# A change to a kernel

A Trainium2 kernel in raw Bass for eight cores. Each change is traced through the code before it is run; then its result is given, and at the end why.

## The inputs

From the reference program:

~~~python
D_MODEL = 1024
BATCH = 16
SEQ = 256
DEPTH = 2
DEC_BATCH = 8
DEC_SEQ = 2048
PAST_LEN = 256
EPS = 1e-6
NEG_INF = -1e30
GRID_W = 64
N_A_LAYERS = (DEPTH + 1) // 2
N_C_LAYERS = DEPTH // 2
H_A = 4
DK_A = 128
DV_A = 128
A_KEY = H_A * DK_A
A_WIDTH = H_A * DV_A
HGRN_CHUNK = 32
H_B = 8
DH_B = 64
B_WIDTH = H_B * DH_B
NA_KH = 8
NA_KW = 16
NA_COL_BLOCK = 16
NA_BAND = NA_COL_BLOCK + NA_KW
NA_N_COL_BLOCKS = GRID_W // NA_COL_BLOCK
CTX_Q_BLOCK = 128
EVEN_SPLITS = (A_KEY, A_KEY, A_KEY, A_WIDTH, A_WIDTH, B_WIDTH, B_WIDTH, B_WIDTH, B_WIDTH)
EVEN_IN = 3 * A_KEY + 2 * A_WIDTH + 4 * B_WIDTH
W_C = 1024
H_C = 8
BW_C = W_C // H_C
CONV_W = 4
RG_C = 8.0
def setup_inputs(seed: int = 0) -> dict:
    key = jax.random.key(seed)
    ks = jax.random.split(key, 24)
    def nrm(k, shape, s):
        return jax.random.normal(k, shape, jnp.float32) * s
    x_prompt = nrm(ks[0], (BATCH, SEQ, D_MODEL), 1.0)
    x_sample = nrm(ks[1], (DEC_BATCH, DEC_SEQ, D_MODEL), 1.0)
    state_hgrn = nrm(ks[2], (DEC_BATCH, N_A_LAYERS, 2, H_A, DK_A, DV_A), 0.5)
    cache_na_k = nrm(ks[3], (DEC_BATCH, N_A_LAYERS, H_B, PAST_LEN, DH_B), 1.0)
    cache_na_v = nrm(ks[4], (DEC_BATCH, N_A_LAYERS, H_B, PAST_LEN, DH_B), 1.0)
    state_rglru = nrm(ks[5], (DEC_BATCH, N_C_LAYERS, 2, W_C), 0.5)
    c = nrm(ks[6], (DEC_BATCH, D_MODEL), 1.0)
    c_ctx = nrm(ks[7], (D_MODEL,), 1.0)
    norm_gain = 1.0 + nrm(ks[8], (DEPTH, D_MODEL), 0.02)
    w_mod = nrm(ks[9], (DEPTH, D_MODEL, 3 * D_MODEL), D_MODEL ** -0.5)
    b_mod = nrm(ks[10], (DEPTH, 3 * D_MODEL), 0.02)
    w_in_even = nrm(ks[11], (N_A_LAYERS, D_MODEL, EVEN_IN), D_MODEL ** -0.5)
    w_out_even = nrm(ks[12], (N_A_LAYERS, A_WIDTH + B_WIDTH, D_MODEL), (A_WIDTH + B_WIDTH) ** -0.5)
    hgrn_lb_logits = nrm(ks[13], (2, N_A_LAYERS + 1, A_KEY), 0.5)
    hgrn_out_gain = 1.0 + nrm(ks[14], (N_A_LAYERS, H_A, DV_A), 0.02)
    na_rel_bias = nrm(ks[15], (N_A_LAYERS, H_B, 2 * NA_KH - 1, 2 * NA_KW - 1), 0.1)
    w_in_odd = nrm(ks[16], (N_C_LAYERS, D_MODEL, 2 * W_C), D_MODEL ** -0.5)
    w_out_odd = nrm(ks[17], (N_C_LAYERS, W_C, D_MODEL), W_C ** -0.5)
    conv_w = nrm(ks[18], (N_C_LAYERS, CONV_W, W_C), CONV_W ** -0.5)
    conv_b = nrm(ks[19], (N_C_LAYERS, W_C), 0.02)
    rg_gate_w = nrm(ks[20], (N_C_LAYERS, 2, 2, H_C, BW_C, BW_C), BW_C ** -0.5)
    rg_gate_b = nrm(ks[21], (N_C_LAYERS, 2, 2, W_C), 0.02)
    a_pow = jax.random.uniform(ks[22], (N_C_LAYERS, 2, W_C), jnp.float32, 0.9, 0.999)
    a_base = a_pow ** (1.0 / RG_C)
    rg_lambda = jnp.log(a_base) - jnp.log1p(-a_base)
    final_gain = 1.0 + nrm(ks[23], (D_MODEL,), 0.02)
    return {'x_prompt': x_prompt, 'x_sample': x_sample, 'state_hgrn': state_hgrn,
            'cache_na_k': cache_na_k, 'cache_na_v': cache_na_v, 'state_rglru': state_rglru,
            'c': c, 'c_ctx': c_ctx, 'norm_gain': norm_gain, 'w_mod': w_mod, 'b_mod': b_mod,
            'w_in_even': w_in_even, 'w_out_even': w_out_even, 'hgrn_lb_logits': hgrn_lb_logits,
            'hgrn_out_gain': hgrn_out_gain, 'na_rel_bias': na_rel_bias,
            'w_in_odd': w_in_odd, 'w_out_odd': w_out_odd, 'conv_w': conv_w, 'conv_b': conv_b,
            'rg_gate_w': rg_gate_w, 'rg_gate_b': rg_gate_b, 'rg_lambda': rg_lambda,
            'final_gain': final_gain}
~~~

## The kernel

This version passes the check below. Parts that the changes do not touch are left out, as marked.

~~~python
import numpy as np
import concourse.bass as bass
import concourse.mybir as mybir
from concourse.bass_utils import run_bass_kernel_spmd
F32 = mybir.dt.float32
BF16 = mybir.dt.bfloat16
AF = mybir.ActivationFunctionType
ALU = mybir.AluOpType
EPS = 1e-6
class Sig:
    def __init__(self, nc, name, book, whole):
        self.sem = nc.alloc_semaphore(name=name)
# ... lines 13 to 15 left out
    def up(self, key, by=1):
        self.n += by
        self.book[key] = self.n
        return self.sem, by
    def at(self, key):
        return self.sem, self.book[key] if self.whole else 1
# ... lines 22 to 31 left out
    def wait_ge(self, sem, value):
        k = id(sem)
        if self.seen.get(k, 0) < value:
            self.e.wait_ge(sem, value)
            self.seen[k] = value
# ... lines 37 to 42 left out
    def f32(self, n):
        n = (n + 1) // 2 * 2
        assert self.off + n <= self.n, (self.name, self.off, n, self.n)
        v = self.t[:, self.off:self.off + n]
        self.off += n
        return v
    def bf16(self, n):
        m = (n + 3) // 4 * 2
        assert self.off + m <= self.n, (self.name, self.off, m, self.n)
        v = self.t[:, self.off:self.off + m].bitcast(BF16)
        self.off += m
        return v[:, 0:n]
    def reset(self):
        self.off = 0
V_COND, V_NG, V_BMOD, V_LBL, V_OG, V_CW, V_CB, V_GB, V_LAM, V_SRG, NV = 0, 16, 32, 80, 96, 100, 132, 140, 172, 188, 204
SEQS = [(0, 2048, 0, [(0, 2048, -1)]), (2048, 512, 1, [(0, 256, 0), (256, 256, 1)])]
BANDS = [0, 8, 24, 32]
def build_once(book, whole):
    nc = bass.Bass("TRN2", target_bir_lowering=False)
    sg = Signals(nc, book, whole)
    def din(name, shape):
        return nc.dram_tensor(name, list(shape), F32, kind="ExternalInput").ap()
    def dout(name, shape):
        return nc.dram_tensor(name, list(shape), F32, kind="ExternalOutput").ap()
# ... lines 67 to 76 left out
    w_out_e = din("w_out_e", [1024, 1024])
    w_in_o = din("w_in_o", [1024, 2048])
    w_out_o = din("w_out_o", [1024, 1024])
# ... lines 80 to 84 left out
    o_rg = dout("o_rg", [2, 2, 1024])
    xres = nc.dram_tensor("xres", [2560, 1024], F32, kind="Internal").ap()
    gscr = nc.dram_tensor("gscr", [2, 128, 2048], F32, kind="Internal").ap()
    psum = nc.alloc_psum_tensor("psum", [128, 4096], F32).ap()
    banks = [psum[:, 512 * i:512 * (i + 1)] for i in range(8)]
    PA = Arena(nc, "persist", 25700)
    LA = Arena(nc, "phase", 27400)
# ... lines 92 to 96 left out
    ident_f, ones_f, masks = cst[:, 0:128], cst[:, 128:256], cst[:, 256:512].rearrange("p (d t) -> p d t", d=2)
    ident_b = PA.bf16(128)
# ... lines 99 to 111 left out
    rgfin = PA.f32(32).rearrange("p (s d c) -> p s d c", s=2, d=2)
# ... lines 113 to 123 left out
    plan = [("pre",)]
# ... lines 125 to 146 left out
    def lay(ph):
        LA.reset()
        L = NS()
        kind = ph[0]
        if kind == "pre":
            L.raw = [LA.f32(2048).rearrange("p (k n) -> p k n", k=4) for _ in range(4)]
# ... lines 153 to 160 left out
            L.xn = [LA.bf16(1024) for _ in range(8)]
            L.stats = LA.f32(40)
        if kind == "hgrn":
# ... lines 164 to 178 left out
            L.gs = [LA.bf16(512) for _ in range(5)]
            L.sq = LA.f32(512)
            L.rs = [LA.f32(512) for _ in range(2)]
            L.t1 = LA.f32(512)
            L.AB = [[LA.f32(64).rearrange("p (a n) -> p a n", a=2) for _ in range(2)] for _ in range(2)]
# ... lines 184 to 195 stand in the diff
            L.KcT = [LA.bf16(256) for _ in range(2)]
            L.Vc = [LA.bf16(512).rearrange("p (c h m) -> p c h m", c=2, h=2) for _ in range(2)]
            L.rd = LA.f32(512)
# ... lines 199 to 216 stand in the diff
    lays = [lay(ph) for ph in plan]
    def hg_units(h):
        return [(1, h, 0), (0, h, 1), (0, h, 0)]
    def hg_nb(u):
# ... lines 221 to 233 left out
    def hg_place(si, d, n):
        N = 32 if si == 0 else 8
# ... lines 236 to 301 left out
    def at_step(hp, *k):
        return 13 * hp + AT_KINDS.index(k)
# ... lines 304 to 318 left out
    def at_extra():
# ... lines 320 to 324 left out
        for hp in range(4):
# ... lines 326 to 330 left out
            else:
                N = [("N", w, i) for w in range(2) for i in range(4)]
# ... lines 333 to 356 left out
    def at_o(hh, a, j):
        return grid(banks[4 + hh])[:, 4 * (a % 2):4 * (a % 2) + 4, 16 * j:16 * j + 16]
    def rg_turn(c, d, b, gt):
        return 25 * c + (10 * d + 2 * b + gt if gt is not None else 20 + b)
    def rg_s(L, c, d):
        return L.a[(2 * c + 2) % 3] if d == 0 else L.u[(c + 1) % 2][1]
# ... lines 363 to 369 left out
    def out_turned(k):
        return banks[4 + k // 2].bitcast(BF16)[:, 512 * (k % 2):512 * (k % 2 + 1)]
    RG_BLOCKS = [slice(512 * b, 512 * (b + 1)) for b in range(5)]
    def pe_program(pe):
        q = Once(pe)
        def mm8(out, w, c0, n, rhs_of, last):
            for k in range(8):
                ins = pe.matmul(out, lhsT=w[:, k, c0:c0 + n], rhs=rhs_of(k), start=k == 0, stop=k == 7)
            ins.then_inc(*last)
        def turn_tile(p, i, L):
            q.wait_ge(*sg["xn"].at((p, i)))
            if i >= 4 and i % 4 == 0:
# ... lines 382 to 388 stand in the diff
                w = L.wm[cb % 2]
                q.wait_ge(*sg["silub"].at(0))
                q.wait_ge(*sg["wm_dve"].at((l, cb)))
                q.wait_ge(*sg["wm_act"].at((l, cb)))
                if cb < 4:
                    for jj in range(4):
# ... lines 395 to 397 left out
                        for k in range(8):
                            ins = pe.matmul(banks[2 + j % 2][:, 0:2], lhsT=w[:, k, jj * 128:(jj + 1) * 128], rhs=L.silub[:, k, :], start=k == 0, stop=k == 7)
                        ins.then_inc(*sg["mod_mm"].up((l, j)))
                else:
                    q.wait_ge(*sg["screp"].at(0))
                    for c in range(2):
                        if (l, cb) > (0, 4):
                            q.wait_ge(*sg["gate_bc"].at((l, 4, c) if cb == 5 else (0, 5, c)))
                        for k in range(8):
                            ins = pe.matmul(banks[c], lhsT=L.screp[:, k, c, :], rhs=w[:, k, :], start=k == 0, stop=k == 7)
# ... lines 408 to 507 left out
        def attn(p, L):
# ... lines 509 to 539 left out
            def S(n):
                hp, kind, i = AT_STEPS[n]
                QT, KT = L.QT[hp % 2], L.KT[hp % 2]
# ... lines 543 to 545 left out
                q.wait_ge(*sg["at_taken_dve"].at(("Q", hp, {"P": 4, "C": i, "R": i // 2}[kind])))
                if kind == "C":
                    q.wait_ge(*sg["at_taken_dve"].at(("KC", hp)))
                    for c in range(2):
                        for hh in range(2):
                            hs = slice(64 * hh, 64 * hh + 64)
                            ins = pe.matmul(banks[2 * hh + c], lhsT=L.KcT[hp % 2][hs, 128 * c:128 * (c + 1)], rhs=QT[hs, 512 * i:512 * (i + 1)], start=True, stop=True, tile_position=(64 * hh, 0))
                            if c == 1:
                                ins.then_inc(*sg["at_s"].up((n, hh)))
                elif kind == "P":
                    q.wait_ge(*sg["at_taken_dve"].at(("K", hp, 4)))
                    for seg in range(2):
                        for c in range(2):
                            for hh in range(2):
                                hs, t0, k0 = slice(64 * hh, 64 * hh + 64), 2048 + 256 * seg, 4096 + 256 * seg + 128 * c
                                ins = pe.matmul(banks[2 * hh + seg][:, 256 * c:256 * (c + 1)], lhsT=KT[hs, k0:k0 + 128], rhs=QT[hs, t0:t0 + 256], start=True, stop=True, tile_position=(64 * hh, 0))
                                if seg == 1 and c == 1:
                                    ins.then_inc(*sg["at_s"].up((n, hh)))
                else:
                    for ci, ch in enumerate(at_chunks(i)):
                        q.wait_ge(*sg["at_taken_dve"].at(("K", hp, ch // 2)))
                        for j in range(4):
                            for hh in range(2):
# ... lines 569 to 572 left out
                                if ch == at_chunks(i)[-1] and j == 3:
                                    ins.then_inc(*sg["at_s"].up((n, hh)))
            def PV(n):
# ... lines 576 to 584 left out
                for hh in range(2):
# ... lines 586 to 589 left out
                    if kind == "C":
                        for c in range(2):
                            ins = pe.matmul(banks[4 + hh], lhsT=L.Vc[hp % 2][:, c, hh, :], rhs=P[:, 512 * c:512 * (c + 1)], start=c == 0, stop=False)
                    elif kind == "P":
                        for seg in range(2):
                            for c in range(2):
                                ins = pe.matmul(banks[4 + hh][:, 256 * seg:256 * (seg + 1)], lhsT=L.Vp[:, 2 * seg + c, hh, :], rhs=P[:, 512 * seg + 256 * c:512 * seg + 256 * (c + 1)], start=c == 0, stop=c == 1)
# ... lines 597 to 604 left out
            for n in range(52):
                S(n)
                for x in AT_X[n][0]:
                    X(x)
                if n >= 1:
                    PV(n - 1)
                for x in AT_X[n][1]:
# ... lines 612 to 617 stand in the diff
                    if i >= 2:
                        q.wait_ge(*sg["out_res"].at((p, i - 2, half)))
                    for k in range(8):
                        q.wait_ge(*sg["woutg"].at((p, c, k)))
                        ins = pe.matmul(banks[2 * (i % 2) + half], lhsT=yT_all[:, k, 128 * i:128 * (i + 1)], rhs=L.woutg[c][:, k, 512 * half:512 * (half + 1)], start=k == 0, stop=k == 7)
# ... lines 623 to 628 left out
        def rg(p, L):
            turns = []
            def turn(done):
# ... lines 632 to 635 left out
                return banks[5 + n % 3]
            def xb(c, b):
# ... lines 638 to 641 left out
                mm8(banks[b], wslot["rg", c], 256 * (c // 2 % 2), 128, lambda k: hT_all[:, k, RG_BLOCKS[b]], sg["rg_xmm"].up((c, b)))
            def gates(c, d, b):
                q.wait_ge(*sg["rg_xcb"].at((c, b // 4)))
# ... lines 645 to 663 left out
        for p, ph in enumerate(plan):
# ... lines 665 to 667 left out
    def act_program(act):
        q = Once(act)
        def rms(p, i, xt, junk, ssq):
            act.activation(out=junk, in_=xt, func=AF.Square, accum_out=ssq).then_inc(*sg["ssq"].up((p, i)))
            q.wait_ge(*sg["ssq"].at((p, i)))
            act.activation(out=ssq, in_=ssq, func=AF.Sqrt, scale=1.0 / 1024, bias=EPS).then_inc(*sg["rms"].up((p, i)))
        def turned(p, l, g):
            q.wait_ge(*sg["xnT"].at((p, 4 * g + 3)))
# ... lines 676 to 699 left out
        def hgrn(p, L):
# ... lines 701 to 717 left out
            def Lf(u):
                n = 8 * hg_nb(u)
                before = hg_before(u, 1)
                for d in (1, 0):
# ... lines 722 to 727 left out
                    act.activation(out=dst, in_=halves(L.th[d][:, 0:64 * n], n), func=AF.Ln, scale=nhoml[:, d, u[1]:u[1] + 1],
                                   bias=fbias[:, d, u[1]:u[1] + 1]).then_inc(*sg["hg_ln"].up((u, d)))
# ... lines 730 to 752 left out
            def KV(si, h, d, g):
                if d == 1 and g == (3 if si == 0 else 0) and h >= 1:
                    q.wait_ge(*sg["hg_o"].at((si, h - 1, 3 if si == 0 else 0, 1)))
                for n in hg_blocks(d, g):
                    j = hg_place(si, d, n)
                    if not hg_starts(si, j):
                        if j == 0:
                            q.wait_ge(*sg["hg_Sx"].at((h, d)))
                            src = L.Sx[d]
                        else:
                            q.wait_ge(*sg["hg_N"].at((si, h, d, j - 1)))
                            src = L.N[d][(j - 1) % 2]
# ... lines 765 to 782 left out
            def S(si, h, g):
# ... lines 784 to 792 left out
                act.activation(out=L.rs[m % 2], in_=hg_bank("S", si, h, g), func=AF.Ln, scale=1.0 / 128, bias=EPS).then_inc(*sg["hg_taken_act"].up(("S", si, h, g)))
# ... lines 794 to 799 left out
        def attn(p, L):
            def X(x):
                if x[0] == "G":
                    hp, b = x[1:]
                    if hp >= 2:
                        q.wait_ge(*sg["at_y"].at(5 * (hp - 2) + 4))
                    q.wait_ge(*sg["at_x"].at(x))
                    act.activation(out=L.gs[hp % 2][:, 512 * b:512 * (b + 1)], in_=at_xbank(x), func=AF.Silu).then_inc(*sg["at_taken_act"].up(x))
# ... lines 808 to 820 left out
                elif x[0] == "N":
# ... lines 822 to 825 left out
                    act.activation(out=L.stage[n % 2], in_=at_xbank(x), func=AF.Copy).then_inc(*sg["at_taken_act"].up(x))
            def E(n, hh):
# ... lines 828 to 830 left out
                if kind == "R":
                    w = 256 * len(at_chunks(i))
                    q.wait_ge(*sg["at_add"].at((n, hh)))
                    act.activation(out=L.P[hh][n % 2][:, 0:w], in_=L.sb[hh][:, 0:w], func=AF.Exp).then_inc(*sg["at_p"].up((n, hh)))
                else:
                    q.wait_ge(*sg["at_s"].at((n, hh)))
                    act.activation(out=L.P[hh][n % 2], in_=psum[:, 1024 * hh:1024 * (hh + 1)], func=AF.Exp).then_inc(*sg["at_p"].up((n, hh)))
            def D(n):
# ... lines 839 to 842 left out
                for hh in range(2):
                    q.wait_ge(*sg["at_pv"].at((n, hh)))
                    act.activation(out=rd[64 * hh:64 * hh + 64, :], in_=banks[4 + hh][64 - 64 * hh:128 - 64 * hh, :], func=AF.Ln).then_inc(*sg["at_ln"].up((m, hh)))
# ... lines 846 to 849 left out
            for n in range(52):
# ... lines 851 to 853 left out
                E(n, 1)
                if n >= 1 and at_last(n - 1):
                    D(n - 1)
                for x in AT_X[n][1]:
# ... lines 858 to 863 stand in the diff
                if l == 0 and i >= 5 and i % 4 == 1:
                    turned(p, 1, i // 4 - 1)
            if l == 0:
                turned(p, 1, 4)
        def rg(p, L):
            def tap(c):
                xc = L.xc[c % 2]
                for s_, cols in ((0, slice(0, 2048)), (1, slice(2048, 2560))):
                    for b in (range(4) if s_ == 0 else (4,)):
                        q.wait_ge(*sg["rg_xmm"].at((c, b)))
                    if c >= 2:
                        q.wait_ge(*sg["rg_v"].at((c - 2, 1)))
                        q.wait_ge(*sg["rg_xcb"].at((c - 2, s_)))
                    act.activation(out=xc[:, cols], in_=psum[:, cols], func=AF.Identity, scale=cw[:, 2, c:c + 1],
                                   bias=vt[:, V_CB + c:V_CB + c + 1]).then_inc(*sg["rg_tap"].up((c, s_)))
            def tanh(c, d):
                a, u = L.a[(2 * c + d) % 3], L.u[c % 2][d]
                if 2 * c + d >= 3:
                    before = 2 * c + d - 3
                    q.wait_ge(*sg["rg_scan"].at((before // 2, before % 2)))
                if c >= 1:
                    q.wait_ge(*sg["rg_mul"].at((c - 1, d)))
                if c >= 2 and d == 0:
                    q.wait_ge(*sg["rg_y"].at(c - 2))
                for b in range(5):
                    for gt, dst in ((0, a), (1, u)):
                        q.wait_ge(*sg["rg_gtmm"].at((c, d, b, gt)))
                        act.activation(out=dst[:, RG_BLOCKS[b]], in_=banks[5 + rg_turn(c, d, b, gt) % 3], func=AF.Tanh, scale=0.5,
                                       bias=gbh[:, d, gt, c:c + 1]).then_inc(*sg["rg_taken"].up((c, d, b, gt)))
            def silu(c, b):
                if b == 0 and c >= 1:
                    q.wait_ge(*sg["rg_y"].at(c - 1))
                q.wait_ge(*sg["rg_gmm"].at((c, b)))
                act.activation(out=L.gs[:, RG_BLOCKS[b]], in_=banks[5 + rg_turn(c, 0, b, None) % 3], func=AF.Silu).then_inc(*sg["rg_taken"].up((c, 0, b, None)))
            def decay(c):
                for d in range(2):
                    a = L.a[(2 * c + d) % 3]
                    q.wait_ge(*sg["rg_taken"].at((c, d, 4, 1)))
                    act.activation(out=a, in_=a, func=AF.Exp, scale=cc4[:, d, c:c + 1], bias=cc4[:, d, c:c + 1]).then_inc(*sg["rg_a"].up((c, d)))
                for d in range(2):
                    q.wait_ge(*sg["rg_a"].at((c, d)))
                    if c >= 1:
                        q.wait_ge(*(sg["rg_scan"].at((c - 1, 1)) if d == 0 else sg["rg_sum"].at(c - 1)))
                    act.activation(out=rg_s(L, c, d), in_=L.a[(2 * c + d) % 3], func=AF.Square).then_inc(*sg["rg_a2"].up((c, d)))
                for d in range(2):
                    s_ = rg_s(L, c, d)
                    q.wait_ge(*sg["rg_a2"].at((c, d)))
                    act.activation(out=s_, in_=s_, func=AF.Sqrt, scale=-0.25, bias=0.25).then_inc(*sg["rg_s"].up((c, d)))
# ... lines 912 to 930 left out
        act.activation(out=cc1, in_=cc1, func=AF.Ln, bias=1.0).then_inc(*sg["cc_sp"].up(0))
        for p, ph in enumerate(plan):
            stages[ph[0]](p, *ph[1:], lays[p])
            act.drain().then_inc(*sg["phase_end"].up(("act", p)))
            act.wait_ge(sg["phase_end"].sem, 5 * (p + 1))
    def dve_program(dve):
        q = Once(dve)
        def tt(out, in0, in1, op):
            return dve.tensor_tensor(out=out, in0=in0, in1=in1, op=op)
        def ts(out, in0, s1, op0, s2=None, op1=None):
            if op1 is None:
                return dve.tensor_scalar(out=out, in0=in0, scalar1=s1, scalar2=None, op0=op0)
            return dve.tensor_scalar(out=out, in0=in0, scalar1=s1, scalar2=s2, op0=op0, op1=op1)
        def stt(out, in0, s, in1, op0, op1):
            return dve.scalar_tensor_tensor(out=out, in0=in0, scalar=s, in1=in1, op0=op0, op1=op1)
        def scan(out, d0, d1, initial):
            return dve.tensor_tensor_scan(out=out, data0=d0, data1=d1, initial=initial, op0=ALU.mult, op1=ALU.add)
        def turned(p, l, g):
            q.wait_ge(*sg["xnT"].at((p, 4 * g + 3)))
            q.wait_ge(*sg["Amod"].at(l))
            c = out_cond(4 * g)
            for k in range(4, 8):
                ins = ts(hT_all[:, k, 512 * g:512 * (g + 1)], out_turned(k), Amod[:, l, c, k:k + 1], ALU.mult, s2=fm[:, l, k, c:c + 1], op1=ALU.add)
            ins.then_inc(*sg["hT_dve"].up((p, g)))
        def scale_rows(p, i, xt, L):
            ssq, rstd = L.stats[:, 2 * i:2 * i + 1], L.stats[:, 2 * i + 1:2 * i + 2]
# ... lines 957 to 965 stand in the diff
                if n >= 2:
                    l0, cb0 = PRE_W[n - 2][1:]
                    q.wait_ge(*(sg["mod_mm"].at((l0, 4 * cb0 + 3)) if cb0 < 4 else sg["gate_mm"].at((l0, cb0, 1))))
                q.wait_ge(*sg[f"wraw{2 * (n % 2)}"].at((p, n)))
                dve.tensor_copy(out=L.wm[cb % 2][:, 0:4, :], in_=L.raw[2 * (n % 2)]).then_inc(*sg["wm_dve"].up((l, cb)))
            def take(l, cb):
                if cb < 4:
                    for j in range(4 * cb, 4 * cb + 4):
                        q.wait_ge(*sg["mod_mm"].at((l, j)))
                        ts(fm[:, l, j, :], banks[2 + j % 2][:, 0:2], bmod[:, l, j:j + 1], ALU.add).then_inc(*sg["fm"].up((l, j)))
                    if cb == 3:
                        q.wait_ge(*sg["fm"].at((l, 15)))
                        for c in range(2):
                            ins = stt(Amod[:, l, c, :], fm[:, l, 8:16, c], 1.0, ngain[:, l, :], ALU.add, ALU.mult)
# ... lines 980 to 982 left out
                if l == 1:
                    q.wait_ge(*sg["gscr"].at(0))
                for c in range(2):
                    q.wait_ge(*sg["gate_mm"].at((l, cb, c)))
                    n0 = (cb - 4) * 512
                    tt(L.gate_bc[:, c, n0:n0 + 512], banks[c], L.rowt[:, 1024 * l + n0:1024 * l + n0 + 512], ALU.add).then_inc(*sg["gate_bc"].up((l, cb, c)))
# ... lines 989 to 992 left out
            for k in range(8):
                for c in range(2):
                    ins = ts(L.screp[:, k, c, :], L.zer, siluc[:, k, c:c + 1], ALU.add)
# ... lines 996 to 1014 left out
        def hgrn(p, L):
# ... lines 1016 to 1081 left out
            def KV(si, h, d, g):
                m = hg_nth["KV", si, h, d, g]
                q.wait_ge(*sg["hg_kv"].at((m, "all")))
                for n in hg_blocks(d, g):
# ... lines 1086 to 1102 left out
                    else:
                        if j == 0:
                            q.wait_ge(*sg["hg_Sx"].at((h, d)))
                            src = L.Sx[d]
                        else:
                            src = L.N[d][(j - 1) % 2]
# ... lines 1109 to 1134 left out
        def attn(p, L):
            def X(x):
                bk = at_xbank(x)
                if x[0] in ("Q", "K"):
# ... lines 1139 to 1144 left out
                    else:
                        KT = L.KT[hp % 2][:, 1024 * b:]
# ... lines 1147 to 1152 left out
                elif x[0] == "KC":
                    hp = x[1]
                    if hp >= 2:
                        q.wait_ge(*sg["at_s"].at((at_step(hp - 2, "C", 3), 1)))
# ... lines 1157 to 1168 left out
            def A(n, hh):
# ... lines 1170 to 1172 left out
                q.wait_ge(*sg[f"bias{hp % 2}"].at(hp))
# ... lines 1174 to 1176 left out
                q.wait_ge(*sg["at_s"].at((n, hh)))
                for c0, b0, w in at_bias(i):
                    ins = tt(L.sb[hh][:, c0:c0 + w], psum[:, 1024 * hh + c0:1024 * hh + c0 + w], L.bias[hp % 2][:, hh, b0:b0 + w], ALU.add)
                ins.then_inc(*sg["at_add"].up((n, hh)))
            def Y(n):
# ... lines 1182 to 1184 left out
                if m >= 1:
                    q.wait_ge(*sg["at_y"].at(m - 1))
                for hh in range(2):
                    hs = slice(64 * hh, 64 * hh + 64)
                    tt(num[hs, :], banks[4 + hh][hs, :], L.rd[hs, :], ALU.mult).then_inc(*sg["at_num"].up((m, hh)))
                q.wait_ge(*sg["at_num"].at((m, 1)))
                q.wait_ge(*sg["at_taken_act"].at(("G", hp, 4 if m % 5 == 0 else m % 5 - 1)))
                tt(yT_all[:, 4 + hp, at_cols(m)], num, L.gs[hp % 2][:, at_cols(m)], ALU.mult).then_inc(*sg["at_y"].up(m))
# ... lines 1193 to 1204 left out
        def out(p, l, L):
            def add(i):
                q.wait_ge(*sg[f"xin{i // 2 % 3}"].at((p, i // 2)))
                xt = out_x(L, i)
                for half in range(2):
                    hsl = slice(512 * half, 512 * (half + 1))
                    q.wait_ge(*sg["out_mm"].at((p, i, half)))
                    tt(xt[:, hsl], banks[2 * (i % 2) + half], xt[:, hsl], ALU.add).then_inc(*sg["out_res"].up((p, i, half)))
            def final(i):
                xt = out_x(L, i)
                ssq, rstd = L.stats[:, 2 * i:2 * i + 1], L.stats[:, 2 * i + 1:2 * i + 2]
                q.wait_ge(*sg["rms"].at((p, i)))
                dve.reciprocal(out=rstd, in_=ssq).then_inc(*sg["rstd"].up((p, i)))
                q.wait_ge(*sg["rstd"].at((p, i)))
                stt(xt, xt, rstd, L.fg, ALU.mult, ALU.mult).then_inc(*sg["y_rows"].up((p, i)))
            def scale(i):
                if l == 1:
# ... lines 1222 to 1240 stand in the diff
        def rg(p, L):
            def taps(c):
                xc = L.xc[c % 2]
                for s_, (t0, T, n) in enumerate(((0, 2048, 1), (2048, 256, 2))):
                    xb = psum[:, t0:t0 + n * T].rearrange("p (s t) -> p s t", s=n)
                    xo = xc[:, t0:t0 + n * T].rearrange("p (s t) -> p s t", s=n)
                    q.wait_ge(*sg["rg_tap"].at((c, s_)))
                    for j, (o0, o1, i0, i1) in ((0, (2, T, 0, T - 2)), (1, (1, T, 0, T - 1)), (3, (0, T - 1, 1, T))):
                        if j:
                            q.wait_ge(*sg["rg_tap3"].at((c, s_, 0 if j == 1 else 1)))
                        ins = stt(xo[:, :, o0:o1], xb[:, :, i0:i1], cw[:, j, c:c + 1], xo[:, :, o0:o1], ALU.mult, ALU.add)
                        if j < 3:
                            ins.then_inc(*sg["rg_tap3"].up((c, s_, j)))
                    ins.then_inc(*sg["rg_xc"].up((c, s_)))
            def v(c, d):
                u = L.u[c % 2][d]
                q.wait_ge(*sg["rg_taken"].at((c, d, 4, 1)))
                q.wait_ge(*sg["rg_xc"].at((c, 1)))
# ... lines 1259 to 1264 stand in the diff
                    if d == 0:
                        ins = scan(u[:, sl], a[:, sl], u[:, sl], init)
# ... lines 1267 to 1272 stand in the diff
                tt(yT_all[:, c, :], L.u[c % 2][0], L.gs, ALU.mult).then_inc(*sg["rg_y"].up(c))
            taps(0)
            for c in range(8):
# ... lines 1276 to 1281 stand in the diff
                    taps(c + 1)
                if c >= 1:
# ... lines 1284 to 1289 stand in the diff
        dve.tensor_copy(out=ident_b, in_=ident_f).then_inc(*sg["cbf"].up(0))
        q.wait_ge(*sg["vt"].at(0))
        tt(lb, lbl[:, :, 0, :], lbl[:, :, 1, :], ALU.subtract).then_inc(*sg["lb_diff"].up(0))
        q.wait_ge(*sg["lb"].at(0))
        ts(oml, lb, -1.0, ALU.mult, s2=1.0, op1=ALU.add).then_inc(*sg["oml"].up(0))
        q.wait_ge(*sg["oml"].at(0))
        ts(homl, oml, 0.5, ALU.mult, s2=1e-30, op1=ALU.max).then_inc(*sg["homl"].up(0))
        ts(nhoml, oml, -0.5, ALU.mult).then_inc(*sg["homl"].up(1))
        ts(fbias, lb, 1.2e-7, ALU.max).then_inc(*sg["homl"].up(2))
        q.wait_ge(*sg["homl"].at(2))
        dve.reciprocal(out=rhoml, in_=homl).then_inc(*sg["hconst"].up(0))
        tt(fbias, fbias, nhoml, ALU.subtract).then_inc(*sg["hconst"].up(1))
        q.wait_ge(*sg["cc_sp"].at(0))
        ts(cc4, cc1, -4.0, ALU.mult)
        ts(gbh, gb, 0.5, ALU.mult)
        for p, ph in enumerate(plan):
            stages[ph[0]](p, *ph[1:], lays[p])
            dve.drain().then_inc(*sg["phase_end"].up(("dve", p)))
            dve.wait_ge(sg["phase_end"].sem, 5 * (p + 1))
    def pool_program(pool):
        q = Once(pool)
        nextw = [0]
        def load_w(n):
            wid, first, last, src, parts = wuses[n]
            nextw[0] = n + 1
            for c0, m, off in parts:
                pool.dma_start(out=wbuf[n % 2][:, :, off:off + m], in_=src[:, :, c0:c0 + m]).then_inc(*sg[f"w{n % 2}"].up(wid, 16))
# ... lines 1317 to 1320 left out
        def nothing(p, *a):
            pass
        def attn(p, L):
            def cached(hp):
                if hp >= 2:
                    q.wait_ge(*sg["at_x"].at(("KC", hp - 2)))
                    q.wait_ge(*sg["at_pv"].at((at_step(hp - 2, "C", 3), 1)))
# ... lines 1328 to 1362 left out
        def rg(p, L):
# ... lines 1364 to 1366 left out
                pool.dma_start(out=L.gw[c % 2], in_=gwd.rearrange("(n c) i j -> c i n j", c=8)[c]).then_inc(*sg[f"gw{c % 2}"].up(c, 16))
            def cast(c):
                for s_, cols in ((0, slice(0, 2048)), (1, slice(2048, 2560))):
                    q.wait_ge(*sg["rg_xc"].at((c, s_)))
# ... lines 1371 to 1389 stand in the diff
            for c in range(8):
                if c + 2 < 8:
                    if c >= 2:
                        q.wait_ge(*sg["rg_gmm"].at((c - 2, 4)))
# ... lines 1394 to 1408 stand in the diff
                load_w(nextw[0])
            stages[ph[0]](p, *ph[1:], lays[p])
            pool.drain().then_inc(*sg["phase_end"].up(("pool", p)))
            pool.wait_ge(sg["phase_end"].sem, 5 * (p + 1))
    def sp_program(sp):
        q = Once(sp)
        def pre(p, L):
            sp.dma_start(out=L.rowt, in_=rows[:, 0:2048]).then_inc(*sg["rowt"].up(0, 16))
            for x in PRE_STEPS:
                if x[0] == "X":
                    jp = x[1]
                    if jp >= 2:
                        q.wait_ge(*sg["xn"].at((p, 2 * jp - 3)))
                    sp.dma_start(out=L.xin[jp % 2], in_=xall[256 * jp:256 * (jp + 1), :].rearrange("(j p) n -> p j n", p=128)).then_inc(*sg[f"xin{jp % 2}"].up((p, jp), 16))
                    continue
                l, cb = x[1:]
                n = PRE_W.index(x)
                src = w_mod[l].rearrange("(k p) n -> p k n", p=128)
                for half, done in ((0, "wm_dve"), (1, "wm_act")):
# ... lines 1428 to 1430 left out
                    sp.dma_start(out=L.raw[r], in_=src[:, 4 * half:4 * half + 4, cb * 512:(cb + 1) * 512]).then_inc(*sg[f"wraw{r}"].up((p, n), 16))
                if (l, cb) == (1, 1):
                    for c in range(2):
                        q.wait_ge(*sg["gate_bc"].at((0, 5, c)))
                    sp.dma_start(out=gscr[0], in_=L.gate_bc.rearrange("p c n -> p (c n)")).then_inc(*sg["gscr"].up(0, 16))
            for c in range(2):
                q.wait_ge(*sg["gate_bc"].at((1, 5, c)))
            sp.dma_start(out=gscr[1], in_=L.gate_bc.rearrange("p c n -> p (c n)")).then_inc(*sg["gscr"].up(1, 16))
            q.wait_ge(*sg["gscr"].at(1))
        def hgrn(p, L):
            for h in range(4):
                for d in range(2):
                    if h >= 1:
                        q.wait_ge(*sg["hg_Sx"].at((h - 1, d)))
                    sp.dma_start(out=L.Sin[d], in_=st_h[d, h]).then_inc(*sg[f"S_in{d}"].up(h, 16))
                for d, seg in ((1, 1), (1, 0), (0, 0), (0, 1)):
                    q.wait_ge(*sg["hg_fin"].at((h, d, seg)))
                    sp.dma_start(out=o_sh[seg, d, h], in_=L.Sout[d][seg]).then_inc(*sg[f"o_sh{d}{seg}"].up(h, 16))
# ... lines 1449 to 1459 stand in the diff
                sp.dma_start(out=(o_k, o_v)[which][i // 2, :, (i % 2) * 128:(i % 2 + 1) * 128, :].rearrange("h t d -> t h d"),
                             in_=L.stage[n % 2].rearrange("p (h d) -> p h d", d=64)).then_inc(*sg[f"okv{n % 2}"].up((p, n), 16))
            for j in range(2):
                q.wait_ge(*sg[f"okv{j}"].at((p, 6 + j)))
# ... lines 1464 to 1470 stand in the diff
                    if l == 0:
                        q.wait_ge(*sg["xn"].at((p, 2 * jp - 5)))
# ... lines 1473 to 1494 stand in the diff
                else:
                    q.wait_ge(*sg["out_res"].at((p, 2 * jp + 1, 1)))
                sp.dma_start(out=dst[256 * jp:256 * (jp + 1), :].rearrange("(j p) n -> p j n", p=128), in_=L.xin[jp % 3]).then_inc(*sg[f"xst{jp % 3}"].up((l, jp), 16))
                if jp + 3 < 10:
                    load(jp + 3)
# ... lines 1500 to 1506 stand in the diff
        for p, ph in enumerate(plan):
            stages[ph[0]](p, *ph[1:], lays[p])
            sp.drain().then_inc(*sg["phase_end"].up(("sp", p)))
            sp.wait_ge(sg["phase_end"].sem, 5 * (p + 1))
        sp.wait_ge(*sg["o_rg"].at(0))
# ... lines 1512 to 1562 left out
def kernel(x_prompt, x_sample, state_hgrn, cache_na_k, cache_na_v, state_rglru, c, c_ctx, norm_gain,
# ... lines 1564 to 1599 left out
    R = res.results
# ... lines 1601 to 1609 left out
~~~

## The check

Each version is built for the chip and then run in the instruction-level simulator with its race detector on. The run must end, and the outputs must be finite and agree with the reference within bounds. A version can fail by a data race, a semaphore race, a deadlock, NaN or inf, wrong values, a read of memory that it has not written, or a refusal by the build. The simulator fills memory that was never written with NaN and refuses most reads of bytes that still belong to an earlier tile. The race detector takes semaphore waits and drains, with what follows from them, as order. Queue order serves between TensorE's matmuls and transposes, except in the row-tile case below; on another engine it does not order a compute instruction's write after an earlier compute instruction's read, whatever the distance. It also counts as data races, when nothing orders them, two engines on one PSUM bank and 32-partition quadrant, reads included; two matmuls from different row tiles of one tiling mode into one bank and quadrant; and two Pool instructions in which different Q7 cores both read or both write the same 16 partitions, the cores being counted from each operand's start partition. A wait on an engine's compute instruction covers its earlier compute instructions. Most reads of SBUF or PSUM bytes last written under another tensor's name are refused, padding included.

## Change 1, to the kernel above

~~~diff
--- before.py
+++ after.py
@@ -184,12 +184,13 @@
             L.dec = [[LA.f32(32) for _ in range(2)] for _ in range(2)]
             L.BH = [LA.f32(2) for _ in range(2)]
         if kind == "attn":
-            L.QT, L.gs = ([LA.bf16(2560) for _ in range(2)] for _ in range(2))
-            L.KT = [LA.bf16(4608) for _ in range(2)]
+            L.QT, L.gs, L.KT, L.bias = ([None, None] for _ in range(4))
+            for n in range(2):
+                L.QT[n], L.gs[n], L.KT[n] = LA.bf16(2560), LA.bf16(2560), LA.bf16(4608)
+                L.bias[n] = LA.f32(2 * 1280).rearrange("p (h q) -> p h q", h=2)
             L.VT = [LA.bf16(1024) for _ in range(2)]
             L.Vb = LA.bf16(8 * 4 * 256).rearrange("p (a j h m) -> p a j h m", a=8, j=4, h=2)
             L.Vp = LA.bf16(4 * 256).rearrange("p (i h m) -> p i h m", i=4, h=2)
-            L.bias = [LA.f32(2 * 1280).rearrange("p (h q) -> p h q", h=2) for _ in range(2)]
             L.sb = [LA.f32(768) for _ in range(2)]
             L.P = [[LA.bf16(1024) for _ in range(2)] for _ in range(2)]
             L.kc = [LA.bf16(256).rearrange("p (c m) -> p c m", c=2) for _ in range(2)]
@@ -199,18 +200,22 @@
             L.num = LA.f32(512)
             L.stage = [LA.f32(512) for _ in range(2)]
         if kind == "out":
+            L.gate = LA.f32(2048).rearrange("p (c n) -> p c n", c=2)
+            L.raw = [LA.f32(1024) for _ in range(8)]
             L.woutg = [LA.bf16(8 * 1024).rearrange("p (k n) -> p k n", k=8) for _ in range(2)]
-            L.raw = [LA.f32(1024) for _ in range(4)]
-            L.gate = LA.f32(2048).rearrange("p (c n) -> p c n", c=2)
             L.xin = [LA.f32(2048).rearrange("p (j n) -> p j n", j=2) for _ in range(3)]
-            L.fg = LA.f32(1024)
             L.junk = LA.bf16(1024)
-            L.xn = [LA.bf16(1024) for _ in range(8)]
             L.stats = LA.f32(40)
+            if ph[1] == 0:
+                L.xn = [LA.bf16(1024) for _ in range(4)]
+            else:
+                L.fg = LA.f32(1024)
+                L.fin = LA.f32(128)
         if kind == "rg":
             L.xc = [LA.f32(2560) for _ in range(2)]
+            L.u = [[LA.f32(2560) for _ in range(2)] for _ in range(2)]
             L.a = [LA.f32(2560) for _ in range(3)]
-            L.u = [[LA.f32(2560) for _ in range(2)] for _ in range(2)]
+            L.xc[1], L.u[0][0] = L.u[0][0], L.xc[1]
             L.xcb, L.gs = LA.bf16(2560), LA.bf16(2560)
             L.gw = [LA.bf16(512).rearrange("p (n j) -> p n j", j=128) for _ in range(2)]
         return L
@@ -382,7 +387,7 @@
                 q.wait_ge(*sg["hT_act"].at((p, i // 4 - 1)))
                 q.wait_ge(*sg["hT_dve"].at((p, i // 4 - 1)))
             for k in range(8):
-                ins = pe.transpose(out=out_turned(k)[:, 128 * (i % 4):128 * (i % 4 + 1)], in_=L.xn[i % 8][:, 128 * k:128 * (k + 1)], identity=ident_b)
+                ins = pe.transpose(out=out_turned(k)[:, 128 * (i % 4):128 * (i % 4 + 1)], in_=L.xn[i % len(L.xn)][:, 128 * k:128 * (k + 1)], identity=ident_b)
             ins.then_inc(*sg["xnT"].up((p, i)))
         def pre(p, L):
             def W(l, cb):
@@ -612,6 +617,8 @@
                     X(x)
             PV(51)
         def out(p, l, L):
+            if l == 1:
+                pe.transpose(out=banks[4][0:32, 0:128], in_=rgfin.rearrange("p s d c -> p (s d c)"), identity=ident_f).then_inc(*sg["rg_turned"].up(0))
             for i in range(20):
                 c = out_cond(i)
                 for half in range(2):
@@ -858,6 +865,9 @@
                     X(x)
             D(51)
         def out(p, l, L):
+            if l == 1:
+                q.wait_ge(*sg["rg_turned"].at(0))
+                act.activation(out=L.fin[0:32, :], in_=banks[4][0:32, 0:128], func=AF.Copy).then_inc(*sg["rg_last"].up(0))
             for i in range(20):
                 q.wait_ge(*sg["out_res"].at((p, i, 1)))
                 rms(p, i, out_x(L, i), L.junk, L.stats[:, 2 * i:2 * i + 1])
@@ -957,9 +967,9 @@
             q.wait_ge(*sg["rms"].at((p, i)))
             dve.reciprocal(out=rstd, in_=ssq).then_inc(*sg["rstd"].up((p, i)))
             q.wait_ge(*sg["rstd"].at((p, i)))
-            if i >= 8:
-                q.wait_ge(*sg["xnT"].at((p, i - 8)))
-            ts(L.xn[i % 8], xt, rstd, ALU.mult).then_inc(*sg["xn"].up((p, i)))
+            if i >= len(L.xn):
+                q.wait_ge(*sg["xnT"].at((p, i - len(L.xn))))
+            ts(L.xn[i % len(L.xn)], xt, rstd, ALU.mult).then_inc(*sg["xn"].up((p, i)))
         def pre(p, L):
             def cast(l, cb):
                 n = PRE_W.index(("W", l, cb))
@@ -1222,19 +1232,22 @@
                     final(i)
                 else:
                     scale_rows(p, i, out_x(L, i), L)
-            q.wait_ge(*sg["gate_t"].at(p))
+            def gated(c, k):
+                q.wait_ge(*sg[f"wraw{k}"].at((l, k)))
+                tt(L.woutg[c][:, k, :], L.raw[k], L.gate[:, c, :], ALU.mult).then_inc(*sg["woutg"].up((p, c, k)))
+            q.wait_ge(*sg["gate_t"].at(l))
             for k in range(8):
-                q.wait_ge(*sg[f"wraw{k % 4}"].at((p, k)))
-                for c in range(2):
-                    tt(L.woutg[c][:, k, :], L.raw[k % 4], L.gate[:, c, :], ALU.mult).then_inc(*sg["woutg"].up((p, c, k)))
+                gated(0, k)
             if l == 1:
                 q.wait_ge(*sg["fg"].at(p))
             for i in range(20):
                 add(i)
                 if i >= 1:
                     scale(i - 1)
-                if l == 0 and i >= 6 and i % 4 == 2:
+                if l == 0 and i >= 5 and i % 4 == 1:
                     turned(p, 1, i // 4 - 1)
+                if i in (2, 3, 4, 6, 7, 8, 10, 11):
+                    gated(1, (2, 3, 4, 6, 7, 8, 10, 11).index(i))
             scale(19)
             if l == 0:
                 turned(p, 1, 4)
@@ -1259,6 +1272,9 @@
                 stt(u, u, 1.0, L.xc[c % 2], ALU.add, ALU.mult).then_inc(*sg["rg_v"].up((c, d)))
             def scans(c, d):
                 a, u = L.a[(2 * c + d) % 3], L.u[c % 2][d]
+                q.wait_ge(*sg["rg_v"].at((c, d)))
+                q.wait_ge(*sg["rg_s"].at((c, d)))
+                tt(u, u, rg_s(L, c, d), ALU.mult).then_inc(*sg["rg_mul"].up((c, d)))
                 q.wait_ge(*sg["rg_mul"].at((c, d)))
                 for t0, T, init in ((0, 2048, srg[:, d, c:c + 1]), (2048, 256, 0.0), (2304, 256, 0.0)):
                     sl = slice(t0, t0 + T)
@@ -1267,6 +1283,14 @@
                     else:
                         ins = scan(u[:, sl][:, ::-1], a[:, sl][:, ::-1], u[:, sl][:, ::-1], init)
                 ins.then_inc(*sg["rg_scan"].up((c, d)))
+            def total(c):
+                for d in range(2):
+                    q.wait_ge(*sg["rg_scan"].at((c, d)))
+                    last = L.u[c % 2][d][:, 2048:2560].rearrange("p (s t) -> p s t", s=2)[:, :, 255 if d == 0 else 0]
+                    ins = dve.tensor_copy(out=rgfin[:, :, d, c], in_=last)
+                ins.then_inc(*sg["rg_fin"].up(c))
+                q.wait_ge(*sg["rg_fin"].at(c))
+                tt(L.u[c % 2][0], L.u[c % 2][0], L.u[c % 2][1], ALU.add).then_inc(*sg["rg_sum"].up(c))
             def y(c):
                 q.wait_ge(*sg["rg_sum"].at(c))
                 q.wait_ge(*sg["rg_taken"].at((c, 0, 4, None)))
@@ -1276,6 +1300,7 @@
                 if c >= 1:
                     scans(c - 1, 0)
                     scans(c - 1, 1)
+                    total(c - 1)
                 v(c, 0)
                 v(c, 1)
                 if c + 1 < 8:
@@ -1284,6 +1309,7 @@
                     y(c - 1)
             scans(7, 0)
             scans(7, 1)
+            total(7)
             y(7)
         stages = dict(pre=pre, hgrn=hgrn, attn=attn, out=out, rg=rg)
         q.wait_ge(*sg["cst"].at(0))
@@ -1371,19 +1397,6 @@
                     if c >= 1:
                         q.wait_ge(*sg["rg_gtmm"].at((c - 1, 1, 4, 1)))
                     pool.tensor_copy(out=L.xcb[:, cols], in_=L.xc[c % 2][:, cols]).then_inc(*sg["rg_xcb"].up((c, s_)))
-            def mul(c, d):
-                u = L.u[c % 2][d]
-                q.wait_ge(*sg["rg_v"].at((c, d)))
-                q.wait_ge(*sg["rg_s"].at((c, d)))
-                pool.tensor_tensor(out=u, in0=u, in1=rg_s(L, c, d), op=ALU.mult).then_inc(*sg["rg_mul"].up((c, d)))
-            def total(c):
-                for d in range(2):
-                    q.wait_ge(*sg["rg_scan"].at((c, d)))
-                    last = L.u[c % 2][d][:, 2048:2560].rearrange("p (s t) -> p s t", s=2)[:, :, 255 if d == 0 else 0]
-                    ins = pool.tensor_copy(out=rgfin[:, :, d, c], in_=last)
-                ins.then_inc(*sg["rg_fin"].up(c))
-                q.wait_ge(*sg["rg_fin"].at(c))
-                pool.tensor_tensor(out=L.u[c % 2][0], in0=L.u[c % 2][0], in1=L.u[c % 2][1], op=ALU.add).then_inc(*sg["rg_sum"].up(c))
             gates(0)
             gates(1)
             cast(0)
@@ -1394,15 +1407,8 @@
                     load_w(worder["rg", c + 2])
                 if c >= 1 and c + 1 < 8:
                     gates(c + 1)
-                if c >= 1:
-                    mul(c - 1, 0)
-                    mul(c - 1, 1)
-                    total(c - 1)
                 if c + 1 < 8:
                     cast(c + 1)
-            mul(7, 0)
-            mul(7, 1)
-            total(7)
         stages = dict(pre=pre, hgrn=hgrn, attn=attn, out=nothing, rg=rg)
         for p, ph in enumerate(plan):
             while nextw[0] < len(wuses) and (nextw[0] < 2 or wuses[nextw[0] - 2][2] < p) and p >= 1:
@@ -1449,11 +1455,22 @@
             for d in range(2):
                 for seg in range(2):
                     q.wait_ge(*sg[f"o_sh{d}{seg}"].at(3))
+        def load_gate(l):
+            sp.dma_start(out=lays[plan.index(("out", l))].gate.rearrange("p c n -> p (c n)"), in_=gscr[l]).then_inc(*sg["gate_t"].up(l, 16))
+        def load_wout(l, k):
+            src = (w_out_e, w_out_o)[l]
+            sp.dma_start(out=lays[plan.index(("out", l))].raw[k], in_=src[k * 128:(k + 1) * 128, :]).then_inc(*sg[f"wraw{k}"].up((l, k), 16))
         def attn(p, L):
             for hp in range(4):
                 if hp >= 2:
                     q.wait_ge(*sg["at_add"].at((at_step(hp - 2, "R", 7), 1)))
                 sp.dma_start(out=L.bias[hp % 2], in_=pm[:, hp * 2560:(hp + 1) * 2560].rearrange("p (h q) -> p h q", h=2)).then_inc(*sg[f"bias{hp % 2}"].up(hp, 16))
+            q.wait_ge(*sg["at_s"].at((at_step(2, "R", 7), 1)))
+            q.wait_ge(*sg["at_add"].at((at_step(2, "R", 7), 1)))
+            q.wait_ge(*sg["at_y"].at(14))
+            load_gate(0)
+            for k in range(5):
+                load_wout(0, k)
             for n in range(8):
                 which, i = n // 4, n % 4
                 q.wait_ge(*sg["at_taken_act"].at(("N", which, i)))
@@ -1464,7 +1481,6 @@
         def out(p, l, L):
             src = xall if l == 0 else xres
             dst = xres if l == 0 else y_all
-            wsrc = w_out_e if l == 0 else w_out_o
             def load(jp):
                 if jp >= 3:
                     q.wait_ge(*sg[f"xst{jp % 3}"].at((l, jp - 3)))
@@ -1473,22 +1489,16 @@
                 if l == 1:
                     q.wait_ge(*sg[f"xst{jp % 3}"].at((0, jp)))
                 sp.dma_start(out=L.xin[jp % 3], in_=src[256 * jp:256 * (jp + 1), :].rearrange("(j p) n -> p j n", p=128)).then_inc(*sg[f"xin{jp % 3}"].up((p, jp), 16))
-            sp.dma_start(out=L.gate.rearrange("p c n -> p (c n)"), in_=gscr[l]).then_inc(*sg["gate_t"].up(p, 16))
-            for k in range(8):
-                if k >= 4:
-                    q.wait_ge(*sg["woutg"].at((p, 1, k - 4)))
-                sp.dma_start(out=L.raw[k % 4], in_=wsrc[k * 128:(k + 1) * 128, :]).then_inc(*sg[f"wraw{k % 4}"].up((p, k), 16))
-                if k == 3:
-                    load(0)
+            for k in range(5 if l == 0 else 3, 8):
+                load_wout(l, k)
+            load(0)
             if l == 1:
                 sp.dma_start(out=L.fg, in_=rows[:, 2048:3072]).then_inc(*sg["fg"].up(p, 16))
             load(1)
             load(2)
             if l == 1:
-                for s_ in range(2):
-                    for d in range(2):
-                        sp.dma_start(out=o_rg[s_, d].rearrange("(c p o) -> p c o", p=128, o=1), in_=rgfin[:, s_, d, :].unsqueeze(2),
-                                     allow_slow_non_contiguous=True).then_inc(*sg["o_rg"].up(0, 16))
+                q.wait_ge(*sg["rg_last"].at(0))
+                sp.dma_start(out=o_rg.rearrange("s d (c p) -> (s d c) p", p=128), in_=L.fin[0:32, :]).then_inc(*sg["o_rg"].up(0, 16))
             for jp in range(10):
                 if l == 1:
                     q.wait_ge(*sg["y_rows"].at((p, 2 * jp + 1)))
@@ -1500,7 +1510,12 @@
             for jp in range(7, 10):
                 q.wait_ge(*sg[f"xst{jp % 3}"].at((l, jp)))
         def rg(p, L):
-            pass
+            q.wait_ge(*sg["rg_v"].at((6, 1)))
+            q.wait_ge(*sg["rg_xcb"].at((6, 1)))
+            q.wait_ge(*sg["rg_y"].at(6))
+            load_gate(1)
+            for k in range(3):
+                load_wout(1, k)
         stages = dict(pre=pre, hgrn=hgrn, attn=attn, out=out, rg=rg)
         sp.dma_start(out=cst, in_=consts).then_inc(*sg["cst"].up(0, 16))
         sp.dma_start(out=vt, in_=vecs).then_inc(*sg["vt"].up(0, 16))
~~~

### Trace

1. The hunks, in the diff's order.
- Attn layout: `QT`, `gs`, `KT`, `bias` are interleaved per parity.
- Out layout: `gate` and eight `raw` come first; `xn` has 4 slots (l=0) or none; `fg`, `fin` exist only for l=1.
- Rg layout: `u` stands before `a`, and `xc[1]` and `u[0][0]` swap places.
- `turn_tile`, `scale_rows`: the `xn` ring becomes `len(L.xn)`.
- PE/ACT `out`: for l=1 `rgfin` is transposed into bank 4 and copied to `fin` (`rg_turned`, `rg_last`).
- DVE `out`: `gated(c, k)`; `turned` one trip earlier; `gate_t` and `wraw{k}` keyed by l.
- DVE/Pool `rg`: the multiply and `total` move from Pool to DVE.
- SP: `load_gate`, `load_wout`, preloads in `attn` and `rg`, one `o_rg` DMA.

2. Attn and out addresses, in f32 columns. `bf16(2560)` takes 1280 and `bf16(4608)` takes 2304, so parity 0 is QT 0-1280, gs 1280-2560, KT 2560-4864, bias 4864-7424; parity 1 starts at 7424. In `out`, `gate` is 0-2048 and `raw[k]` starts at 2048+1024k, so `raw[4]` ends at 7168. The preload of `gate` and `raw[0..4]` thus lies wholly in attn's parity 0.

3. Is parity 0 dead when SP preloads in `attn`? The last user is hp=2. `at_s` of ("R", 7) of hp=2 covers PE's reads of QT and KT. `at_add` of the same step covers DVE's reads of `bias[0]`, and `at_y` 14 covers the reads of `gs[0]` (five per hp, so 10-14 belong to hp=2). Writers come before those readers through `at_taken_dve`, `at_taken_act` and `bias0`. The order of `AT_KINDS` is left out; the `bias` reload for hp+2 already treats ("R", 7) as the last R step. SP takes the `N` blocks only after `at_y` 14; ACT's third `N` needs SP's `okv`, but the block of `at_y` 14 belongs to hp=2 and the `N` extras are in the `else` branch for the last hp. Nothing in the printed lines makes a cycle of this.

4. Space in `out`, limit 27400 columns. For l=0: 2048 + 8192 + 8192 + 6144 + 512 + 40 + 2048 = 27176. For l=1: 2048 + 8192 + 8192 + 6144 + 512 + 40 + 1024 + 128 = 26280. In bytes per partition 108704 against 109600, so it fits. `attn` and `rg` only reorder.

5. Rg preload. Slots: `xc[0]` 0-2560, `u[0][0]` 2560-5120, `xc[1]` 5120-7680. `gate` plus `raw[0..2]` occupies 0-5120. The last users are of c=6: `rg_v` (6, 1) for DVE's reads of `xc[0]`, `rg_xcb` (6, 1) for Pool's cast, `rg_y` 6 for `u[0][0]`. At c=7 `rg_s` for d=1 is `L.u[0][1]`, at 7680, outside the range. This closes.

6. The xn ring of 4. `scale(4)` on DVE at trip i=5 writes slot 0 after `xnT` (p, 0); tile 0's transpose needs `xn` 0 only, and group 0's `turned` follows in the same trip. Tile 4's transpose waits for `hT_dve` of group 0, which that `turned` supplies. At trip 9, `scale(8)` waits for `xnT` (p, 4), already released by trip 5. The PE lines that place `turn_tile` are left out.

7. `gated(1, k)` ends at i=11 with k=7. Condition 1 begins at tile 16 (2048/128), where PE waits for `woutg` (p, 1, k). Trips 2 to 11 need only condition 0 from PE, so no cycle there.

8. Rg on DVE. `scans(c, d)` waits for `rg_v` and `rg_s`, multiplies, waits for its own `rg_mul`, then scans; `total` waits for both `rg_scan` keys and for its own `rg_fin`. The VectorE page of the Trainium skill says that a same-engine read after a write needs a semaphore, and these have one. ACT's `decay(c)` waits for `rg_scan` (c-1, 1) and `rg_sum` c-1, which DVE reaches in trip c before `v(c)`; `scans(c)` comes in trip c+1. No cycle. The tail in `out`: `rgfin` is fp32 [128, 32], its transpose fits bank 4 as [32, 128], ACT copies it after `rg_turned`, and SP stores after `rg_last`. For l=1 bank 4 has no other printed user.

9. The semaphores whose keys changed. `gate_t` is raised only by `load_gate`, with keys 0 and 1, giving 16 and 32, so it is sound. For `wraw{k}` the raise was `.up((p, k), 16)` with p the phase index; it is now `.up((l, k), 16)`. Who else uses these names? `pre` does: DVE waits on `sg[f"wraw{2 * (n % 2)}"].at((p, n))` and SP raises `sg[f"wraw{r}"].up((p, n), 16)`. The plan begins `plan = [("pre",)]`, so p=0 there. Can (l, k) equal some (p, n) on one name?

10. Name by name for l=0. On `wraw0`, `load_wout(0, 0)` uses key (0, 0), and `pre` with n=0 uses `wraw0` with key (0, 0). These are the same key. On `wraw2`, `pre` uses odd n, so (0, 2) is free. `wraw1` and `wraw3` belong to ACT's half; the line for `r` is left out, but if it is 2(n%2)+half, then (0, 3) on `wraw3` collides as well. For l=1 no `pre` key has first index 1.

11. What does a repeated key do? `up` runs `self.n += by` and then `self.book[key] = self.n`, with no check on an existing key; `at` returns `self.book[key] if self.whole else 1`. The key's value is therefore that of the last raise. The book must hold a table per name, or (p, i) of `rms` and (p, n) of `wraw0` would already clash in the passing kernel. The two-pass form (`book`, `whole`) means that waits emitted ahead of the raises take the earlier pass's final values; waits emitted after SP's program take the same final values. Either way (0, 0) on `wraw0` stands for attn's load. With twelve weight blocks (2 layers, 6 `cb`), `pre` raises `wraw0` six times, to 96, and attn's load makes it 112.

12. Followed to the machine. In `pre`, DVE's `cast` for n=0 waits for `wraw0` >= 112. SP's loads in `pre` can bring it to 96 at the very most. The seventh raise stands in SP's `attn`, behind `sp.wait_ge(sg["phase_end"].sem, 5 * (p + 1))` for p=0, which needs DVE's `dve.drain()` at the end of `pre`. DVE cannot drain before the cast, and SP cannot pass before DVE. PE also stops at `q.wait_ge(*sg["wm_dve"].at((l, cb)))`. The waits of the cycle stand in printed lines; even a total other than 112 keeps the attn raise as the value awaited.

13. Could another failure be met first? The stop comes at DVE's first weight cast in `pre`, before any of the preloads, the new rg work or the tail run. It holds on every schedule. Steps 2 to 8 give no competing fault. The forecast is a deadlock in the first phase, from the key (0, 0) of `wraw0` now shared by `pre` and `load_wout(0, 0)`.

Verdict before the run: it deadlocks (chance of passing: 4 in 100).

### Result

The version deadlocked.

~~~text
DeadlockException: Deadlock detected!
simulate(): machine quiescent with 5 timeline(s) still parked — deadlock:
  Core 0: DVE waits for SP, SP waits for DVE.
  Core 0: DVE is stuck at I-10619 (EventSemaphore, just before kernel.py:980): wraw0 (Sem208) is 16 and must be >= 112. SP I-13831 (DMACopy, kernel.py:1437) would add 16, but comes 1 instruction after I-13830, where SP is stuck; 6 more instructions would add to it.
  Core 0: SP is stuck at I-13830 (EventSemaphore, just before kernel.py:1437): wm_dve (Sem102) is 0 and must be >= 1. DVE I-10620 (TensorCopy, kernel.py:980) would add 1, but comes 1 instruction after I-10619, where DVE is stuck; 11 more instructions would add to it.
  Core 0: PL is stuck at I-13664 (EventSemaphore, just before kernel.py:1342): fm (Sem105) is 0 and must be >= 16. DVE I-10624 (TensorScalarPtr, kernel.py:952) would add 1, but comes 5 instructions after I-10619, where DVE is stuck; 31 more instructions would add to it.
  Core 0: ACT is stuck at I-7782 (EventSemaphore, just before kernel.py:695): mod_mm (Sem104) is 0 and must be >= 4. PE I-57 (Matmult, kernel.py:404) would add 1, but comes 9 instructions after I-48, where PE is stuck; 31 more instructions would add to it.
  Core 0: PE is stuck at I-48 (EventSemaphore, just before kernel.py:404): wm_dve (Sem102) is 0 and must be >= 1. DVE I-10620 (TensorCopy, kernel.py:980) would add 1, but comes 1 instruction after I-10619, where DVE is stuck; 11 more instructions would add to it.
~~~

## Trying a fix

Steps 9 to 12 found this: DVE waits for wraw0 >= 112 while it is 16, because `load_wout(0, 0)` re-books key (0, 0). The raise and the wait need a key apart from `pre`'s; the phase index of `out` supplies it. `gate_t` has no such clash.

~~~diff
--- before.py
+++ after.py
@@ -1234,5 +1234,5 @@
                     scale_rows(p, i, out_x(L, i), L)
             def gated(c, k):
-                q.wait_ge(*sg[f"wraw{k}"].at((l, k)))
+                q.wait_ge(*sg[f"wraw{k}"].at((p, k)))
                 tt(L.woutg[c][:, k, :], L.raw[k], L.gate[:, c, :], ALU.mult).then_inc(*sg["woutg"].up((p, c, k)))
             q.wait_ge(*sg["gate_t"].at(l))
@@ -1460,5 +1460,5 @@
         def load_wout(l, k):
             src = (w_out_e, w_out_o)[l]
-            sp.dma_start(out=lays[plan.index(("out", l))].raw[k], in_=src[k * 128:(k + 1) * 128, :]).then_inc(*sg[f"wraw{k}"].up((l, k), 16))
+            sp.dma_start(out=lays[plan.index(("out", l))].raw[k], in_=src[k * 128:(k + 1) * 128, :]).then_inc(*sg[f"wraw{k}"].up((plan.index(("out", l)), k), 16))
         def attn(p, L):
             for hp in range(4):
~~~

In `gated`, p equals `plan.index(("out", l))`, so the raise and its wait share a key, and p is never 0 there. The first cast then waits for 16, and attn's load still books 112. No space or count changes. The risk is a second fault behind the first: the preloads over attn and rg buffers, the four-slot `xn` ring with its left-out PE lines, or the DVE work in `rg`. The printed waits cover these, so passing is likely. Chance of passing: 86 in 100.

The patched version passed the check.

The pass confirms that separate keys on the raise and its wait end the deadlock, and that no second fault hid behind it in the simulator; the patched version was not run on a chip. The patch cures the fault, adds no wait and gives up no preload or other part of the change. The two hunks were tested together only. A key led by a string would serve as well.

## Why change 1 failed

The rule that decides the case is in `up`: `self.n += by` and then `self.book[key] = self.n`, so a second raise under one key overwrites the first value. The waits here are emitted ahead of SP's program, as the instruction numbers in the message show, so they take the later value from the earlier pass. Before the change the key was `(p, k)` with the phase index of `out`, never 0, which kept it apart from the `(p, n)` of `pre`.

A chip would hang too: by the code, the wait for the later value is in the program, and the increments it needs are behind the waiting engine.

The trace in hindsight. The forecast of a deadlock was right, and steps 9 to 12 decided it. Of the seven raises of `wraw0` still to come in the message (I-13831 and "6 more instructions"), five belong to `pre` and two to `load_wout`. The 16 that the section on the fix quotes comes from the message, not from steps 9 to 12. Step 12's 96 is a true ceiling; SP was in fact parked earlier, by `wm_dve` rather than by `phase_end`. Step 10's `wraw3` collision rested on a left-out line for `r` and was not tested alone; the patch changes that key too. Step 3 rested on the unseen `AT_KINDS`, and step 6 on left-out PE lines. The patched version's pass settles both doubts for the simulator.

To carry over. When a change re-keys a semaphore's raises in a table where a later raise overwrites the earlier value, list every other user of that semaphore name and test whether any two keys are equal, the first phase's index 0 included. An equal key does harm where a wait was meant for an earlier raise; the four `o_rg` stores before the change shared key 0 soundly, because their wait wanted the last of them.
